# A change to a kernel

A Trainium2 kernel in raw Bass. Each change is traced through the code before it is run; then its result is given, and at the end why.

## The inputs

From the reference program:

~~~python
D_MODEL = 1024
BATCH = 1
SEQ = 512
DEPTH = 2
GRID_W = 64
CTX_LEN = 256
NORM_EPS = 1e-6
ROPE_BASE = 10000.0
N_MOD = 6
MLA_HEADS = 8
MLA_Q_LORA = 384
MLA_KV_LORA = 256
MLA_NOPE = 64
MLA_ROPE = 32
MLA_V = 64
MLA_WIDTH = MLA_HEADS * MLA_V
MLA_SCALE = (MLA_NOPE + MLA_ROPE) ** -0.5
ATTN_Q_BLOCK = 128
POOL_WINDOWS = (2, 4, 8, 16)
POOL_GROUPS = 4
POOL_GROUP_DIM = 128
POOL_WIDTH = POOL_GROUPS * POOL_GROUP_DIM
SWA_Q_HEADS = 8
SWA_KV_HEADS = 2
SWA_HEAD_DIM = 64
SWA_WINDOW = 128
SWA_BLOCK = 128
SWA_WIDTH = SWA_Q_HEADS * SWA_HEAD_DIM
SWA_SCALE = SWA_HEAD_DIM ** -0.5
N_BRANCHES = 3
IN_SPLITS = (MLA_Q_LORA, MLA_KV_LORA, MLA_ROPE, POOL_WIDTH, SWA_Q_HEADS * SWA_HEAD_DIM, SWA_KV_HEADS * SWA_HEAD_DIM, SWA_KV_HEADS * SWA_HEAD_DIM, N_BRANCHES * D_MODEL)
IN_OFFSETS = tuple(sum(IN_SPLITS[:j]) for j in range(len(IN_SPLITS) + 1))
IN_WIDTH = IN_OFFSETS[-1]
N_EXPERTS = 64
TOP_K = 8
N_GROUPS = 8
TOPK_GROUPS = 4
D_EXPERT = 256
D_SHARED = 256
~~~

The reference program's inputs, by name, type and shape:

~~~text
x: float32 [1, 512, 1024]
c: float32 [1, 1024]
ctx: float32 [1, 256, 1024]
c_ctx: float32 [1024]
w_mod: float32 [2, 1024, 6144]
b_mod: float32 [2, 6144]
g_mix: float32 [2, 1024]
g_ffn: float32 [2, 1024]
w_in: float32 [2, 1024, 5024]
g_mla_q: float32 [2, 384]
g_mla_kv: float32 [2, 256]
w_mla_uq: float32 [2, 384, 768]
w_mla_ukv: float32 [2, 256, 1024]
w_pool: float32 [2, 4, 128, 128]
pool_scale: float32 [2, 512]
swa_sink: float32 [2, 8]
w_br_mla: float32 [2, 512, 1024]
w_br_pool: float32 [2, 512, 1024]
w_br_swa: float32 [2, 512, 1024]
w_out: float32 [2, 1024, 1024]
w_router: float32 [2, 1024, 64]
router_bias: float32 [2, 64]
w_exp_gate: float32 [2, 64, 1024, 256]
w_exp_up: float32 [2, 64, 1024, 256]
w_exp_down: float32 [2, 64, 256, 1024]
w_sh_gate: float32 [2, 1024, 256]
w_sh_up: float32 [2, 1024, 256]
w_sh_down: float32 [2, 256, 1024]
g_final: float32 [1024]
~~~

## The kernel

This version passes the check below. Parts that the changes do not touch are left out, as marked.

~~~python
from contextlib import ExitStack
import concourse.bass as bass
from concourse import mybir
F32, F32R, BF16, I32 = mybir.dt.float32, mybir.dt.float32r, mybir.dt.bfloat16, mybir.dt.int32
ALU, ACT, AX = mybir.AluOpType, mybir.ActivationFunctionType, mybir.AxisListType
P = 128
D, DEPTH, SEQ, CTX = 1024, 2, 512, 256
DK = D // P
TOK = CTX + SEQ
NT, CT = TOK // P, CTX // P
EPS = 1e-6
QL, KVL, ROPE, POOLW, SWQ, SWKV = 384, 256, 32, 512, 512, 128
OFF_CQ, OFF_CKV, OFF_U, OFF_QS, OFF_KS, OFF_G = 0, 384, 672, 1184, 1696, 1952
HEADS, NOPE, VD, HD = 8, 64, 64, 64
# ... lines 15 to 18 left out
E, DE, TOPK, GROUPS, KEEP = 64, 256, 8, 8, 4
ROUTED = 2.5
NEG = -1e30
UW = 800
UC, UL = 8, 8 + CTX + 16
# ... lines 24 to 38 stand in the diff
MASK, MASK2 = 640, 512
def active(l):
    return list(range(NT)) if l < DEPTH - 1 else list(range(CT, NT))
def max_blocks(l):
    return (len(active(l)) * P * TOPK + E * (P - 1)) // P
# ... lines 44 to 47 left out
        self.kind, self.args, self.drain, self.slot, self.fill, self.count = kind, args, drain, slot, fill, count
def make_plan():
    jobs, names, panels = [], {}, []
    counts = {"act": 0, "dve": 0}
    def add(kind, *args, drain=None, panel=None):
        if drain is None:
            jobs.append(Job(kind, args, None, None, None, None))
            return
        counts[drain] += 1
        n = counts["act"] + counts["dve"]
        job = Job(kind, args, drain, (n - 1) % 3, n, counts[drain])
        jobs.append(job)
        names[(kind,) + args] = job
        for p in (panel if isinstance(panel, list) else [panel] if panel else []):
            if not panels or all(q[0] != p for q in panels):
                panels.append([p, job])
            for q in panels:
                if q[0] == p:
                    q[1] = job
    def modulation(l, p, *between):
        add("modr", l, p, drain="act", panel=("mod", l, p))
        for kind, args, kw in between:
# ... lines 70 to 102 left out
    for l in range(DEPTH):
        A = active(l)
# ... lines 105 to 150 left out
        for which in ("gt1", "A2", "B2"):
            for s in streams:
                add("bc", l, which, s, drain="act")
        for i, t in enumerate(A):
            add("o", l, t, drain="dve", panel=[("wo", l, 0), ("wo", l, 1)])
            if i:
                add("f", l, A[i - 1], drain="act")
        for s in streams:
            add("bc", l, "gt2", s, drain="act")
        add("f", l, A[-1], drain="act")
# ... lines 161 to 174 stand in the diff
        add("moe", l)
# ... lines 176 to 184 stand in the diff
    with ExitStack() as stack:
        def sb(name, n, dt=F32, rows=P):
            return stack.enter_context(nc.sbuf_tensor(name, [rows, n], dt))
        def sem(name):
            return stack.enter_context(nc.semaphore(name))
# ... lines 190 to 195 left out
        HT = region("region_h", 6144)
        Q = region("region_q", 6144)
        K = region("region_k", 6144)
        VY = region("region_v", 6144)
        C = region("region_c", 4608)
        ring = region("ring", RING * SLOT)
        con = sb("con", NCONST)
        masks = sb("masks", MASK + MASK2, BF16)
        def cst(name, rows=P):
            a, b = CONSTS[name]
            return con[0:rows, a:b]
        ident = cst("ident")
# ... lines 208 to 210 left out
        vecT = sb("vecT", DEPTH * NVEC)
        modT = sb("modT", DEPTH * 96)
        AB = sb("AB", DEPTH * 32)
# ... lines 214 to 230 stand in the diff
        den, rden = sb("den", 16), sb("rden", 16)
        def split_view(name, n):
            return nc.alloc_sbuf_tensor_at(f"{name}_split", [P, n], F32R, offset=start[name])[:]
# ... lines 234 to 281 left out
        BC["gt2", 0], BC["gt2", 1] = BC["gt1", 0], BC["gt1", 1]
        fb = C[:, 0:2048].rearrange("p (a n) -> p a n", a=2)
        junk = C[:, 2048:3072]
# ... lines 285 to 307 stand in the diff
        filled = sem("filled")
        drained = {"act": sem("drained_act"), "dve": sem("drained_dve")}
        s_x, s_xs, s_xr = sem("s_x"), sem("s_xs"), sem("s_xr")
        s_csm, s_css = sem("s_csm"), sem("s_css")
        ssq_ready, var_ready, rstd_ready, xn_ready = sem("ssq_ready"), sem("var_ready"), sem("rstd_ready"), sem("xn_ready")
        pre_ssq, pre_var, pre_rstd, summed = sem("pre_ssq"), sem("pre_var"), sem("pre_rstd"), sem("summed")
        rms_rec, rms_sqrt, cn_ready = sem("rms_rec"), sem("rms_sqrt"), sem("cn_ready")
# ... lines 315 to 322 left out
        w_ready, s_w = sem("w_ready"), [sem("s_w0"), sem("s_w1")]
        sh_silu, sh_ready, s_sh = sem("sh_silu"), sem("sh_ready"), [sem("s_sh0"), sem("s_sh1")]
        setup_dve, s_zero, tab_ready = sem("setup_dve"), sem("s_zero"), sem("tab_ready")
        s_turns = sem("s_turns")
        cT_zero = sem("cT_zero")
        s_row, s_hz, s_acc1, sink_neg = sem("s_row"), sem("s_hz"), sem("s_acc1"), sem("sink_neg")
# ... lines 329 to 338 stand in the diff
            ins.then_inc(chain[e][0], 1)
            eng.wait_ge(chain[e][0], chain[e][1])
        def after(eng, *name):
            j = names[name]
            eng.wait_ge(drained[j.drain], j.count)
        def full(l, kind):
            return l < DEPTH - 1 or kind in ("ckv", "kr", "ks")
        def pview(ps, everything, rows=P):
# ... lines 347 to 364 left out
        def column(l, which, s, k):
            if which in ("A1", "A2"):
                at = l * 32 + (16 if which == "A2" else 0) + 2 * k + s
                return AB[:, at:at + 1]
            at = l * 96 + 2 * (8 * {"sh1": 0, "gt1": 2, "B2": 3, "gt2": 5}[which] + k) + s
            return modT[:, at:at + 1]
# ... lines 371 to 384 left out
        def split_piece(l, i):
            if i < 4:
                key, at = ("ks", l), 512 * i
            else:
                key, at = (("qs", l), 512 * (i - 4)) if i < 12 else (("u", l), 512 * (i - 12))
# ... lines 390 to 415 left out
        block = stack.enter_context(nc.Block())
        def loop_end(eng):
            eng.drain().then_inc(loops_done, 1)
# ... lines 419 to 424 stand in the diff
                at = 0
                for v in (b_mod, g_mix, g_ffn, pool_scale, g_mla_q, g_mla_kv):
                    rows = v.shape[1] // P
                    sp.dma_start(layer_vecs[l][at:at + rows, :], v[l].rearrange("(k p) -> k p", p=P)).then_inc(s_vecs[l], 16)
# ... lines 429 to 472 left out
            def load_panel(n):
                key, _ = panels[n]
# ... lines 475 to 486 left out
            for l in range(1, DEPTH):
                load_vectors(l)
# ... lines 489 to 494 stand in the diff
                load_until(("qs", l))
                sp.wait_ge(filled, names["yT", l, "m", NT - 1].fill)
                sp.dma_start(cs_s, rope_swa).then_inc(s_css, 16)
                load_until(("wo", l, 1))
                sp.wait_ge(filled, names["b", l, 3, 2, 1].fill)
                if l == 0:
                    sp.dma_start(XT[:, 0:CT, :], ctx[0].rearrange("(t p) d -> p t d", p=P)).then_inc(s_xr, 16)
                    sp.dma_start(XT[:, CT:NT, :], x[0].rearrange("(t p) d -> p t d", p=P)).then_inc(s_xr, 16)
                else:
# ... lines 504 to 510 stand in the diff
                    for g, w in enumerate((w_exp_gate, w_exp_up)):
                        sp.dma_start(wgu[s][:, g, :, :].rearrange("p k n -> p (k n)"),
                                     w[l][bass.ds(e, 1), :, :].rearrange("e (p k) n -> (e p) (k n)", p=P))\
                            .then_inc(sl[f"wgu{s}"], 16)
                def load_down(e, s):
                    sp.dma_start(wdn[s].rearrange("p c n -> p (c n)"),
                                 w_exp_down[l][bass.ds(e, 1), :, :].rearrange("e (p c) n -> (e p) (c n)", p=P))\
                        .then_inc(sl[f"wdn{s}"], 16)
                def expert(n):
                    return sp.value_load(tab[0:1, bass.ds(n, 1)], min_val=0, max_val=E - 1)
# ... lines 521 to 538 stand in the diff
                    sp.dma_start(BC["A2", 0], g_final.partition_broadcast(P)).then_inc(s_gfin, 16)
                for i, t in enumerate(A):
                    for a in range(2):
                        sp.dma_start(comb[i][:, a, :], ACC[a][t * P:t * P + P, :]).then_inc(s_comb[i], 16)
# ... lines 543 to 552 left out
        def _(pe):
            mm = nc.tensor.matmul
            def panel(key):
# ... lines 556 to 574 left out
            def weights2(l, what, col, n):
# ... lines 576 to 578 left out
                for k in range(DK):
                    _, at, high = split_piece(l, i0 + k // per)
# ... lines 581 to 583 left out
            def turn(ps, tiles):
                for at, t in tiles:
# ... lines 586 to 645 stand in the diff
            pe.wait_ge(s_con, 16)
            fills = []
            for job in jobs:
# ... lines 649 to 681 left out
                elif kind in ("cq", "ckv", "kr"):
                    l = a[0]
                    col, width, key = {"cq": (0, 384, "cq"), "ckv": (0, 288, "ckv"), "kr": (256, 288, "ckv")}[kind]
                    col += P * a[1] if len(a) > 1 else 0
                    w = chunks(panel((key, l)), DK, width)
                    rows = ROPE if kind == "kr" else P
# ... lines 688 to 881 left out
                elif kind == "tab":
                    after(pe, "end", a[0])
                    mm(ps[0:1, 0:TABN], onesb[0:E, 0:1], Gb[0:E, :], start=True, stop=True)
                    mm(ps[0:1, 128:128 + TABN], nbb[0:E, 0:1], Gb[0:E, :], start=True, stop=True)
                    last = mm(ps[0:1, 256:257], nbb[0:E, 0:1], onesb[0:E, 0:1], start=True, stop=True)
# ... lines 887 to 896 stand in the diff
        def _(act):
            A_ = nc.scalar.activation
# ... lines 899 to 902 left out
            def moe(l):
                sl = L[l]
                act.wait_ge(tab_ready, l + 1)
                n_blocks = act.value_load(tab[0:1, 2 * TABN:2 * TABN + 1], min_val=1, max_val=max_blocks(l))
                def tokens(s, count):
                    act.wait_ge(sl["tr_done"], count)
                    copy(xgT[:, s, 0:4, :], m_tr[:, 0:512].rearrange("p (k s) -> p k s", k=4)).then_inc(sl["xgT_a"], 1)
                def silu(s, count):
                    act.wait_ge(sl["gu_done"], count)
                    A_(s1[:, s, :], m_gu[s][:, 0:DE], ACT.Silu).then_inc(sl["silu_done"], 1)
                act.sem_inc(sl["y_a"], 1)
                tokens(0, 1)
                silu(0, 1)
                tokens(1, 2)
                with act.Fori(0, max_turns(l) // UNROLL) as m:
                    with act.If(UNROLL * m < n_blocks):
                        for r in range(UNROLL):
# ... lines 920 to 925 stand in the diff
                                act.wait_ge(sl[f"scat{1 - s}"], 16 * (UNROLL // 2 * m + r // 2 + 1))
                                copy(yb[:, 1 - s, 0:512], m_y[:, 0:512]).then_inc(sl["y_a"], 1)
            def weights_high(l, i):
                at = loaded(act, gate_key(l, i))
                if i == 0:
                    act.wait_ge(filled, names["yT", l, "s", NT - 1].fill)
# ... lines 932 to 936 left out
            for job in jobs:
# ... lines 938 to 1111 left out
                for i in split_now(kind, a) if kind != "qsp" else ():
                    key, at, high = split_piece(l, i)
# ... lines 1114 to 1120 left out
        def _(dve):
            vec = nc.vector
            tt, ts, stt = vec.tensor_tensor, vec.tensor_scalar, vec.scalar_tensor_tensor
            def link(ins):
                step("dve", dve, ins)
# ... lines 1126 to 1144 left out
            def route(l, t):
# ... lines 1146 to 1174 left out
                link(tt(t3, sc, t2, ALU.mult))
                link(vec.tensor_reduce(total, t3, AX.X, ALU.add))
                link(vec.reciprocal(inv, total))
# ... lines 1178 to 1248 stand in the diff
                    t = A[i]
                    if l < DEPTH - 1:
                        dve.wait_ge(pre_ssq, NT * l + i + 1)
                        inv_mean(ssq[:, t:t + 1], ssq[:, t:t + 1], D).then_inc(pre_var, 1)
# ... lines 1253 to 1259 left out
                for i, t in enumerate(A):
# ... lines 1261 to 1263 left out
                    tt(XT[:, t, :], XT[:, t, :], a[:, 0, :], ALU.add).then_inc(combined, 1)
                    if i:
                        finish(i - 1)
                finish(len(A) - 1)
            vec.memset(cT[:], 0.0).then_inc(cT_zero, 1)
# ... lines 1269 to 1275 stand in the diff
                mine = job.drain == "dve"
                l = a[0] if a else 0
                last = None
                if kind == "mod" and a == (0, 0):
                    dve.wait_ge(ssq_ready, norm_no(l, 0))
                    inv_mean(ssq[:, 0:NT], ssq[:, 0:NT], D).then_inc(var_ready, 1)
# ... lines 1282 to 1382 left out
                elif kind == "PV" and a[2] % HEADS == HEADS - 1:
                    _, br, i = a
# ... lines 1385 to 1400 left out
                elif kind == "b":
                    _, n2, b, cc = a
# ... lines 1403 to 1417 left out
                elif kind == "o":
# ... lines 1419 to 1430 left out
                    inv_mean(ssq[:, t:t + 1], ssq[:, t:t + 1], D).then_inc(var_ready, 1)
                    dve.wait_ge(rstd_ready, norm_no(l, n + 1))
                    if n >= 2:
                        after(dve, "f", l, active(l)[n - 2])
                        dve.wait_ge(s_h[n % 2], store_no(l, n) - 16)
                    fr = fb[:, n % 2, :]
# ... lines 1437 to 1455 stand in the diff
                    link(vec.tensor_reduce(endc[0:E, 8:9], endc[0:E, 1:1 + MAXB], AX.X, ALU.add))
                    last = vec.tensor_copy(nbb[0:E, 0:1], endc[0:E, 8:9])
                elif kind == "end":
                    link(vec.tensor_copy(endc[0:E, 9:10], ps[0:E, 0:1]))
                    last = ts(Gb[0:E, :], cst("iotan", E), endc[0:E, 9:10], None, ALU.is_ge)
# ... lines 1461 to 1467 stand in the diff
                    last = None
# ... lines 1469 to 1479 stand in the diff
                    dve.sem_inc(drained["dve"], 1)
                if kind == "T" and a[1] == "m" and a[2] in HALF:
                    k = HALF.index(a[2])
                    dve.wait_ge(h_high, DK * l + k + 1)
                    tt(h_lo[:, k, :], hT[:, k, :], h_hi[:, k, :], ALU.subtract).then_inc(h_low, 1)
                for i in split_now("S" if kind == "T" else kind, a) if kind in ("T", "qsp") else ():
                    _, at, high = split_piece(l, i)
# ... lines 1487 to 1489 left out
        def _(pool):
            gp = nc.gpsimd
            turns = s_turns
            def link(ins):
                step("pool", pool, ins)
# ... lines 1495 to 1509 left out
            for l in range(DEPTH):
# ... lines 1511 to 1515 left out
                for g in range(4):
# ... lines 1517 to 1528 left out
                    for start, n in ((UL, SEQ), (UC, CTX))[:2 if l < DEPTH - 1 else 1]:
                        for side in range(2):
                            v = w[:, start + side * (n - 8):start + side * (n - 8) + 8]
                            ins = gp.tensor_tensor(v, v, edge[:, side, :], ALU.mult)
                        link(ins)
                    for start, n in ((UL, SEQ), (UC, CTX))[:2 if l < DEPTH - 1 else 1]:
                        ins = gp.tensor_tensor(u[:, start:start + n], w[:, start:start + n], u[:, start:start + n], ALU.subtract)
                    ins.then_inc(pooled, 1)
                    pool.wait_ge(pooled, 4 * l + g + 1)
                for n, t in enumerate(A):
# ... lines 1539 to 1592 stand in the diff
                    a = comb[i]
                    pool.wait_ge(s_comb[i], 32 * (l + 1))
                    gp.tensor_tensor(a[:, 0, :], a[:, 0, :], a[:, 1, :], ALU.add).then_inc(summed, 1)
def constants():
    import numpy as np
    con = np.zeros((P, NCONST), np.float32)
    def put(name, v):
        a, b = CONSTS[name]
        con[:, a:b] = v
    i = np.arange(P)
    put("ident", np.eye(P))
    put("ones", 1.0)
# ... lines 1605 to 1616 stand in the diff
        for j in range(8):
            edges[g, 0, j] = w / (j + w // 2 - max(j - w // 2, 0))
# ... lines 1619 to 1625 stand in the diff
    def rope(dim):
        n = dim // 4
        t = np.arange(SEQ)
        inv = np.float32(10000.0) ** (-np.arange(n, dtype=np.float32) / np.float32(n))
        table = np.zeros((P, 2, SEQ), np.float32)
        for p in range(P):
            part, f = p % dim // n, p % n
            pos = (t // 64 if part < 2 else t % 64).astype(np.float32)
            ang = pos * inv[f]
# ... lines 1635 to 1641 stand in the diff
def kernel(**inputs):
    import numpy as np
    import concourse.bacc as bacc
# ... lines 1645 to 1655 left out
~~~

## The check

Each version is built for the chip and then run in the instruction-level simulator with its race detector on. The run must end, and the outputs must be finite and agree with the reference within bounds. A version can fail by a data race, a semaphore race, a deadlock, NaN or inf, wrong values, a read of memory that it has not written, or a refusal by the build. The simulator fills memory that was never written with NaN and refuses most reads of bytes that still belong to an earlier tile.

## Change 1, to the kernel above

~~~diff
--- before.py
+++ after.py
@@ -24,15 +24,16 @@
 MAXB = TOK // P
 TABN = 120
 UNROLL = 4
+DEPTH_W = 4
+LISTN = E * MAXB
 HROW = D + E
 RING, SLOT = 3, 4096
 NVEC = 73
 V_B, V_GM, V_GF, V_PS, V_GQ, V_GKV = 0, 48, 56, 64, 68, 71
 CONSTS = {}
 _at = 0
-for _name, _n in (("ident", 128), ("ones", 128), ("perm16", 128), ("perm8", 128), ("tri", 128), ("tokid", 3 * NT), ("sel2", 2),
-                  ("thr", MAXB), ("iotan", TABN), ("dummy", 1), ("negdummy", 1), ("edges", 64), ("lower", 64),
-                  ("slot1", TOK)):
+for _name, _n in (("ident", 128), ("ones", 128), ("perm16", 128), ("perm8", 128), ("tri", 128), ("sel2", 2),
+                  ("thr", MAXB), ("iotan", TABN), ("edges", 64), ("lower", 64), ("listbase", E)):
     CONSTS[_name] = (_at, _at + _n)
     _at += _n
 NCONST = _at
@@ -161,14 +162,14 @@
         for t in A:
             add("r", l, t, drain="act", panel=("router", l))
         for i, t in enumerate(A):
-            if i == len(A) - 1:
-                for u in A:
-                    add("pos", l, u, drain="dve")
+            add("sg", l, t, drain="dve", panel=("shgu", l))
+            if i < len(A) - 1:
+                add("pos", l, t, drain="dve")
+            if i == len(A) - 2:
+                add("pos", l, A[-1], drain="dve")
                 add("cnt", l, drain="dve")
                 add("end", l, drain="dve")
                 add("tab", l, drain="dve")
-                add("first", l)
-            add("sg", l, t, drain="dve", panel=("shgu", l))
             for u in A[i - 1:i] + (A[-1:] if i == len(A) - 1 else []):
                 add("sT", l, u, drain="act")
                 add("sd", l, u, drain="act", panel=("shd", l))
@@ -176,9 +177,11 @@
     return jobs, names, panels
 def build(nc, x, c, ctx, c_ctx, w_mod, b_mod, g_mix, g_ffn, w_in, g_mla_q, g_mla_kv, w_mla_uq, w_mla_ukv, w_pool,
           pool_scale, swa_sink, w_br_mla, w_br_pool, w_br_swa, w_out, w_router, router_bias, w_exp_gate, w_exp_up,
-          w_exp_down, w_sh_gate, w_sh_up, w_sh_down, g_final, consts, mask, rope_mla, rope_swa, out):
+          w_exp_down, w_sh_gate, w_sh_up, w_sh_down, g_final, consts, mask, rope_mla, rope_swa,
+          choice, nobody, out):
     H = nc.dram_tensor("h_rows", [TOK + P, HROW], F32, kind="Internal").ap()
     ACC = [nc.dram_tensor(f"acc{i}", [TOK + P, D], F32, kind="Internal").ap() for i in range(2)]
+    LISTS = [nc.dram_tensor(f"slot_list{l}", [P * LISTN, 1], I32, kind="Internal").ap() for l in range(DEPTH)]
     XS = nc.dram_tensor("x_saved", [TOK, D], F32, kind="Internal").ap()
     jobs, names, panels = make_plan()
     panel_no = {p[0]: n for n, p in enumerate(panels)}
@@ -214,17 +217,19 @@
         ssq, rstd = sb("ssq", 8), sb("rstd", 8)
         zero = sb("zero", 256)
         scores = sb("scores", NT * E)
-        posm = sb("posm", NT * E)
+        key = sb("key", 3 * E)
+        over = sb("over", E * (MAXB - 1))
+        best = sb("best", 8)
+        place = sb("place", NT * 8, I32)
+        choices = sb("choices", NT * 8, I32)
         rt = sb("rt", 6 * E)
         rsm = sb("rsm", 64)
         Mb = sb("Mb", NT * E, BF16)
-        onesb, trib, tokb = sb("onesb", P, BF16), sb("trib", P, BF16), sb("tokb", 3 * NT, BF16)
+        onesb, trib = sb("onesb", P, BF16), sb("trib", P, BF16)
         nbb, Gb = sb("nbb", 2, BF16), sb("Gb", TABN, BF16)
         endc = sb("endc", 16)
         tab = sb("tab", 2 * TABN + 8, I32, 1)
-        idx = sb("idx", 4, I32)
-        idxf = sb("idxf", 2)
-        pcol = sb("pcol", 3)
+        idx_in, idx_out = sb("idx_in", 4, I32), sb("idx_out", 2, I32)
         bias = sb("bias", DEPTH * E)
         sink = sb("sink", 2 * DEPTH * HEADS)
         mx, nb = sb("mx", 4), sb("nb", 32)
@@ -285,23 +290,23 @@
         otmp = C[:, 3072:4096]
         Wt = rt[:, 4 * E:6 * E].rearrange("p (a n) -> p a n", a=2)
         tabf = rt[0:1, 0:2 * TABN + 8]
-        xg = C[:, 0:2 * HROW].rearrange("p (a n) -> p a n", a=2)
+        xg = [w[:, HROW * i:HROW * i + HROW] for w in (C, HT) for i in range(2)]
         s1 = C[:, 2176:2688].rearrange("p (a n) -> p a n", a=2)
         hb = C[:, 2688:3200].rearrange("p (a n) -> p a n", a=2)
         hTb = C[:, 3200:3712].rearrange("p (a n) -> p a n", a=2)
-        oh = C[:, 3712:4480].bitcast(BF16).rearrange("p (a t s) -> p a t s", a=2, t=NT)
+        slots = C[:, 3712:3712 + LISTN].bitcast(I32)
         xgT = Q[:, 0:2048].rearrange("p (a k s) -> p a k s", a=2, k=DK)
         yb = Q[:, 2048:4096].rearrange("p (a n) -> p a n", a=2)
-        WSL = [K, VY]
+        WSL = [K, VY, ring[:, 0:6144], ring[:, 6144:12288]]
         wgu = [w[:, 0:4096].rearrange("p (g k n) -> p g k n", g=2, k=DK) for w in WSL]
         wdn = [w[:, 4096:6144].rearrange("p (c n) -> p c n", c=2) for w in WSL]
-        comb = [w[:, 2048 * i:2048 * i + 2048].rearrange("p (a n) -> p a n", a=2) for w in WSL for i in range(3)]
+        comb = [w[:, 2048 * i:2048 * i + 2048].rearrange("p (a n) -> p a n", a=2) for w in WSL[0:2] for i in range(3)]
         PS = stack.enter_context(nc.psum_tensor("ps", [P, 4096], F32))
         slot = [PS[:, 1024 * i:1024 * i + 1024] for i in range(3)]
         OB = [PS[:, 3072:3584], PS[:, 3584:4096]]
         m_gu = [PS[:, 0:512], PS[:, 512:1024]]
         m_tr, m_y = PS[:, 1024:2048], PS[:, 2048:3072]
-        m_h, m_i = PS[:, 3072:3328], PS[:, 3584:3587]
+        m_h = PS[:, 3072:3328]
         s_con, s_vec, s_mask = sem("s_con"), sem("s_vec"), sem("s_mask")
         s_vecs = [sem(f"s_vecs{l}") for l in range(DEPTH)]
         s_panel = [sem(f"s_panel{i}") for i in range(RING)]
@@ -329,10 +334,12 @@
         s_comb, combined, s_out = [sem(f"s_comb{i}") for i in range(NT)], sem("combined"), sem("s_out")
         s_gfin, fin_ready = sem("s_gfin"), sem("fin_ready")
         loops_done, layer_done = sem("loops_done"), sem("layer_done")
-        L = [{n: sem(f"{n}_{l}") for n in ("wgu0", "wgu1", "wdn0", "wdn1", "gu_done", "tr_done", "hT_done", "idx_done",
-                                             "dn_done", "silu_done", "h_ready", "xgT_a", "xgT_b", "hT_ev", "idx_ready",
-                                             "oh_ready", "y_a", "y_b", "gat0", "gat1", "scat0", "scat1", "idx_copied", "idx_low")}
+        L = [{n: sem(f"{n}_{l}") for n in ("wgu0", "wgu1", "wgu2", "wgu3", "wdn0", "wdn1", "wdn2", "wdn3",
+                                             "gu_done", "tr_done", "hT_done", "dn_done", "silu_done", "h_ready",
+                                             "xgT_a", "xgT_b", "hT_ev", "y_a", "y_b", "gat0", "gat1", "gat2", "gat3",
+                                             "scat0", "scat1", "listed", "list_in", "slots_ready")}
              for l in range(DEPTH)]
+        s_choice, s_empty, placed = sem("s_choice"), sem("s_empty"), sem("placed")
         chain = {e: [sem(f"chain_{e}"), 0] for e in ("act", "dve", "pool")}
         def step(e, eng, ins):
             chain[e][1] += 1
@@ -419,6 +426,7 @@
         @block.sync
         def _(sp):
             sp.dma_start(con[:], consts).then_inc(s_con, 16)
+            sp.dma_start(choices[:], choice).then_inc(s_choice, 16)
             sp.dma_start(vecs[0:8, :], c.rearrange("a (k p) -> (a k) p", p=P)).then_inc(s_vec, 16)
             sp.dma_start(vecs[8:16, :], c_ctx.rearrange("(k p) -> k p", p=P)).then_inc(s_vec, 16)
             def load_vectors(l):
@@ -489,6 +497,8 @@
             load_until(("mod", 0, 3))
             sp.dma_start(mask_in, mask).then_inc(s_mask, 16)
             for l in range(DEPTH):
+                sp.dma_start(LISTS[l].rearrange("(p n) a -> p (n a)", p=P), nobody).then_inc(s_empty, 16)
+            for l in range(DEPTH):
                 A = active(l)
                 sp.dma_start(cs_m, rope_mla).then_inc(s_csm, 16)
                 load_until(("uq", l))
@@ -504,7 +514,12 @@
                     sp.dma_start(XT[:, CT:NT, :], XS[CTX:TOK, :].rearrange("(t p) d -> p t d", p=P)).then_inc(s_xr, 16)
                 load_until(("shd", l))
                 sl = L[l]
+                def store_shared(n):
+                    after(sp, "sd", l, A[n])
+                    sp.dma_start(ACC[0][A[n] * P:A[n] * P + P, :], yb[:, n % 2, :]).then_inc(s_sh[n % 2], 16)
                 sp.wait_ge(filled, names["o", l, A[-1]].fill)
+                for n in range(len(A) - 2):
+                    store_shared(n)
                 sp.wait_ge(tab_ready, l + 1)
                 n_blocks = sp.value_load(tab[0:1, 2 * TABN:2 * TABN + 1], min_val=1, max_val=max_blocks(l))
                 def load_gate_up(e, s):
@@ -521,18 +536,24 @@
                 for n in range(2):
                     load_gate_up(expert(n), n)
                     load_down(expert(n), n)
-                sp.wait_ge(sl["gu_done"], 1)
-                load_gate_up(expert(2), 0)
+                sp.wait_ge(sl["listed"], 16 * TOPK * len(A))
+                sp.dma_start(slots, LISTS[l].rearrange("(p n) a -> p (n a)", p=P)).then_inc(sl["list_in"], 16)
+                for n in (len(A) - 2, len(A) - 1):
+                    store_shared(n)
+                sp.wait_ge(filled, names["sd", l, A[-1]].fill)
+                for n in range(2, DEPTH_W):
+                    load_gate_up(expert(n), n)
+                    load_down(expert(n), n)
                 with sp.Fori(0, max_turns(l) // UNROLL) as m:
                     with sp.If(UNROLL * m < n_blocks):
                         for r in range(UNROLL):
-                            n, s = UNROLL * m + r + 1, (r + 1) % 2
-                            with sp.If(n + 2 < n_blocks):
+                            n = UNROLL * m + r
+                            with sp.If(n + DEPTH_W < n_blocks):
+                                e = expert(n + DEPTH_W)
                                 sp.wait_ge(sl["gu_done"], n + 1)
-                                load_gate_up(expert(n + 2), s)
-                            with sp.If(n + 1 < n_blocks):
-                                sp.wait_ge(sl["dn_done"], n)
-                                load_down(expert(n + 1), 1 - s)
+                                load_gate_up(e, r)
+                                sp.wait_ge(sl["dn_done"], n + 1)
+                                load_down(e, r)
                 loop_end(sp)
                 sp.wait_ge(loops_done, 5 * (l + 1))
                 if l == DEPTH - 1:
@@ -586,60 +607,47 @@
                     last = nc.tensor.transpose(ps[0:t.shape[1], at:at + t.shape[0]], t, ident[0:t.shape[0], 0:t.shape[0]])
                 return last
             tiles_done = [0]
-            def moe(l, part):
+            def moe(l):
                 sl = L[l]
                 pe.wait_ge(tab_ready, l + 1)
                 n_blocks = pe.value_load(tab[0:1, 2 * TABN:2 * TABN + 1], min_val=1, max_val=max_blocks(l))
-                A = active(l)
-                def slots_of(n, count):
-                    pe.wait_ge(sl["oh_ready"], count)
-                    for i, t in enumerate(A):
-                        last = mm(m_i, oh[:, n % 2, t, :], tokb[:, 3 * t:3 * t + 3], start=i == 0, stop=i == len(A) - 1)
-                    last.then_inc(sl["idx_done"], 1)
                 def turn_tokens(s, gathered):
                     pe.wait_ge(sl[f"gat{s}"], gathered)
-                    v = xg[:, s, 0:D].rearrange("s (p k) -> s k p", k=DK)
+                    v = xg[s][:, 0:D].rearrange("s (p k) -> s k p", k=DK)
                     turn(m_tr, [(k * P, v[:, k, :]) for k in range(DK)]).then_inc(sl["tr_done"], 1)
-                def gate_up(s, turns, n):
-                    pe.wait_ge(sl[f"wgu{s}"], 32 * turns)
+                def gate_up(w, turns, n):
+                    s = w % 2
+                    pe.wait_ge(sl[f"wgu{w}"], 32 * turns)
                     pe.wait_ge(sl["xgT_a"], n + 1)
                     pe.wait_ge(sl["xgT_b"], n + 1)
                     for k in range(DK):
-                        last = mm(m_gu[s], xgT[:, s, k, :], wgu[s][:, :, k, :], start=k == 0, stop=k == DK - 1)
+                        last = mm(m_gu[s], xgT[:, s, k, :], wgu[w][:, :, k, :], start=k == 0, stop=k == DK - 1)
                     last.then_inc(sl["gu_done"], 1)
                 def turn_hidden(s, n):
                     pe.wait_ge(sl["h_ready"], n + 1)
                     hv = hb[:, s, :].rearrange("s (p c) -> s c p", c=2)
                     turn(m_h, [(cc * P, hv[:, cc, :]) for cc in range(2)]).then_inc(sl["hT_done"], 1)
-                if part == "first":
-                    slots_of(0, 1)
-                    pe.wait_ge(sl["idx_ready"], 1)
-                    slots_of(1, 2)
-                    return
                 turn_tokens(0, 16)
                 gate_up(0, 1, 0)
                 turn_tokens(1, 16)
-                slots_of(2, 3)
                 turn_hidden(0, 0)
                 with pe.Fori(0, max_turns(l) // UNROLL) as m:
                     with pe.If(UNROLL * m < n_blocks):
                         for r in range(UNROLL):
-                            n, s = UNROLL * m + r + 1, (r + 1) % 2
-                            half = UNROLL // 2 * m
+                            n, s, w, before = UNROLL * m + r + 1, (r + 1) % 2, (r + 1) % UNROLL, r
                             with pe.If(n < n_blocks):
-                                gate_up(s, half + (r + 1) // 2 + 1, n)
-                                turn_tokens(1 - s, 16 * (half + (r + 2) // 2 + 1))
-                                pe.wait_ge(sl["idx_ready"], n + 2)
-                                slots_of(r + 1, n + 3)
+                                gate_up(w, m + (r + 1) // UNROLL + 1, n)
+                            with pe.If(n + 1 < n_blocks):
+                                turn_tokens((r + 2) % UNROLL, 16 * (m + (r + 2) // UNROLL + 1))
                             with pe.If(n <= n_blocks):
-                                pe.wait_ge(sl[f"wdn{1 - s}"], 16 * (half + r // 2 + 1))
+                                pe.wait_ge(sl[f"wdn{before}"], 16 * (m + 1))
                                 pe.wait_ge(sl["hT_ev"], n)
                                 pe.wait_ge(sl["y_a"], n)
                                 pe.wait_ge(sl["y_b"], n)
                                 for side in range(2):
                                     for cc in range(2):
                                         last = mm(m_y[:, 512 * side:512 * side + 512], hTb[:, 1 - s, cc * P:cc * P + P],
-                                                  wdn[1 - s][:, cc, 512 * side:512 * side + 512], start=cc == 0, stop=cc == 1)
+                                                  wdn[before][:, cc, 512 * side:512 * side + 512], start=cc == 0, stop=cc == 1)
                                 last.then_inc(sl["dn_done"], 1)
                             with pe.If(n < n_blocks):
                                 turn_hidden(s, n)
@@ -887,10 +895,8 @@
                 elif kind == "moe":
                     for before in fills[-3:]:
                         pe.wait_ge(drained[before.drain], before.count)
-                    moe(a[0], "turns")
+                    moe(a[0])
                     loop_end(pe)
-                elif kind == "first":
-                    moe(a[0], "first")
                 if job.drain:
                     last.then_inc(filled, 1)
         @block.scalar
@@ -920,6 +926,7 @@
                             n, s = UNROLL * m + r + 1, (r + 1) % 2
                             with act.If(n < n_blocks):
                                 silu(s, n + 1)
+                            with act.If(n + 1 < n_blocks):
                                 tokens(1 - s, n + 2)
                             with act.If(n <= n_blocks):
                                 act.wait_ge(sl["dn_done"], n)
@@ -1178,71 +1185,56 @@
                 if n >= 2:
                     dve.wait_ge(s_w[n % 2], store_no(l, n) - 16)
                 ts(Wt[:, n % 2, :], t3, inv, ROUTED, ALU.mult, ALU.mult).then_inc(w_ready, 1)
-            def moe(l, part):
+            def place_tokens(l, t, ps):
+                M, (base, u, b) = Mb[:, t * E:t * E + E], (key[:, i * E:i * E + E] for i in range(3))
+                n = active(l).index(t)
+                a, _ = CONSTS["thr"]
+                levels = con[:, a + 1:a + MAXB].unsqueeze(1).broadcast_to([P, E, MAXB - 1])
+                past = over[:].rearrange("p (e k) -> p e k", e=E)
+                stt(base, ps[:, 0:E], float(LISTN), cst("listbase"), ALU.mult, ALU.add)
+                link(tt(past, ps[:, 0:E].unsqueeze(2).broadcast_to([P, E, MAXB - 1]), levels, ALU.is_gt))
+                vec.tensor_reduce(b, past, AX.X, ALU.add).then_inc(drained["dve"], 1)
+                dve.wait_ge(drained["dve"], names["pos", l, t].count)
+                link(stt(u, b, 1.0 - P * LISTN, base, ALU.mult, ALU.add))
+                link(tt(u, u, M, ALU.mult))
+                link(vec.max(best[:], u))
+                ts(place[:, 8 * n:8 * n + 8], best[:], -1.0, None, ALU.add).then_inc(placed, 1)
+            def moe(l):
                 sl = L[l]
-                A = active(l)
-                a0 = A[0]
                 n_blocks = dve.value_load(tab[0:1, 2 * TABN:2 * TABN + 1], min_val=1, max_val=max_blocks(l))
-                def one_hot(n, s):
-                    e = dve.value_load(tab[0:1, bass.ds(n, 1)], min_val=0, max_val=E - 1)
-                    b = dve.value_load(tab[0:1, bass.ds(n + TABN, 1)], min_val=0, max_val=MAXB - 1)
-                    a, _ = CONSTS["slot1"]
-                    slots = con[:, bass.ds(a + b * P, P)].unsqueeze(1).broadcast_to([P, len(A), P])
-                    rows = posm[:, a0 * E:NT * E].rearrange("p (t e) -> p t e", e=E)[:, :, bass.ds(e, 1)]
-                    tt(oh[:, s, a0:NT, :], slots, rows.broadcast_to([P, len(A), P]), ALU.is_equal)\
-                        .then_inc(sl["oh_ready"], 1)
-                    return e
-                def take_index(count, i4):
-                    dve.wait_ge(sl["idx_done"], count)
-                    vec.tensor_copy(pcol[:], m_i).then_inc(sl["idx_copied"], 1)
-                    dve.wait_ge(sl["idx_copied"], count)
-                    stt(idxf[:, 0:1], pcol[:, 2:3], cst("negdummy"), pcol[:, 0:1], ALU.mult, ALU.add)\
-                        .then_inc(sl["idx_low"], 1)
-                    dve.wait_ge(sl["idx_low"], count)
-                    stt(idx[:, i4:i4 + 1], idxf[:, 0:1], cst("dummy"), pcol[:, 1:2], ALU.add, ALU.add)\
-                        .then_inc(sl["idx_ready"], 1)
                 def tokens(s, count):
                     dve.wait_ge(sl["tr_done"], count)
                     vec.tensor_copy(xgT[:, s, 4:8, :], m_tr[:, 512:1024].rearrange("p (k s) -> p k s", k=4))\
                         .then_inc(sl["xgT_b"], 1)
-                def hidden(s, n):
+                def hidden(s, w, n):
                     e = dve.value_load(tab[0:1, bass.ds(n, 1)], min_val=0, max_val=E - 1)
                     dve.wait_ge(sl["silu_done"], n + 1)
-                    stt(hb[:, s, :], s1[:, s, :], xg[:, s, bass.ds(e + D, 1)], m_gu[s][:, DE:2 * DE],
+                    stt(hb[:, s, :], s1[:, s, :], xg[w][:, bass.ds(e + D, 1)], m_gu[s][:, DE:2 * DE],
                         ALU.mult, ALU.mult).then_inc(sl["h_ready"], 1)
                 def turned_hidden(s, n):
                     dve.wait_ge(sl["hT_done"], n + 1)
                     vec.tensor_copy(hTb[:, s, :], m_h).then_inc(sl["hT_ev"], 1)
-                if part == "first":
-                    one_hot(0, 0)
-                    one_hot(1, 1)
-                    take_index(1, 0)
-                    take_index(2, 1)
-                    one_hot(2, 0)
-                    return
+                dve.wait_ge(sl["list_in"], 16)
+                ts(slots, slots, 3, None, ALU.logical_shift_right).then_inc(sl["slots_ready"], 1)
                 dve.sem_inc(sl["y_b"], 1)
                 tokens(0, 1)
-                hidden(0, 0)
+                hidden(0, 0, 0)
                 tokens(1, 2)
-                take_index(3, 2)
                 turned_hidden(0, 0)
-                one_hot(3, 1)
                 with dve.Fori(0, max_turns(l) // UNROLL) as m:
                     with dve.If(UNROLL * m < n_blocks):
                         for r in range(UNROLL):
                             n, s = UNROLL * m + r + 1, (r + 1) % 2
                             with dve.If(n < n_blocks):
-                                hidden(s, n)
+                                hidden(s, (r + 1) % UNROLL, n)
+                            with dve.If(n + 1 < n_blocks):
                                 tokens(1 - s, n + 2)
-                                dve.wait_ge(sl[f"scat{s}"], 16 * (UNROLL // 2 * m + (r + 1) // 2 + 1))
-                                take_index(n + 3, (r + 3) % 4)
                             with dve.If(n <= n_blocks):
                                 dve.wait_ge(sl["dn_done"], n)
                                 dve.wait_ge(sl[f"scat{1 - s}"], 16 * (UNROLL // 2 * m + r // 2 + 1))
                                 vec.tensor_copy(yb[:, 1 - s, 512:1024], m_y[:, 512:1024]).then_inc(sl["y_b"], 1)
                             with dve.If(n < n_blocks):
                                 turned_hidden(s, n)
-                                one_hot(n + 3, 1 - s)
             def combine(l):
                 A = active(l)
                 def finish(i):
@@ -1269,7 +1261,6 @@
             dve.wait_ge(s_con, 16)
             vec.tensor_copy(onesb[:], cst("ones"))
             vec.tensor_copy(trib[:], cst("tri"))
-            vec.tensor_copy(tokb[:], cst("tokid"))
             vec.memset(zero[:], 0.0).then_inc(s_zero, 1)
             for job in jobs:
                 kind, a, ps = job.kind, job.args, slot[job.slot] if job.drain else None
@@ -1437,19 +1428,17 @@
                     link(stt(fr, XT[:, t, :], rstd[:, t:t + 1], BC["A2", s], ALU.mult, ALU.mult))
                     tt(fr, fr, BC["B2", s], ALU.add).then_inc(f_ready, 1)
                 elif kind == "r":
-                    if a[1] < NT - 2:
+                    if active(l).index(a[1]) < 2:
                         route(l, a[1])
                 elif kind == "sg":
                     n = active(l).index(a[1])
                     dve.wait_ge(sh_silu, n + 1 + (NT if l else 0))
                     last = tt(hb[:, n % 2, :], s1[:, n % 2, :], ps[:, DE:2 * DE], ALU.mult)
-                    last.then_inc(drained["dve"], 1)
-                    last = None
-                    if n < 2:
-                        route(l, NT - 2 + n)
                 elif kind == "pos":
-                    t = a[1]
-                    last = tt(posm[:, t * E:t * E + E], ps[:, 0:E], Mb[:, t * E:t * E + E], ALU.mult)
+                    place_tokens(l, a[1], ps)
+                    n = active(l).index(a[1])
+                    if n + 2 < len(active(l)):
+                        route(l, active(l)[n + 2])
                 elif kind == "cnt":
                     link(vec.tensor_copy(endc[0:E, 0:1], ps[0:E, 0:1]))
                     link(ts(endc[0:E, 1:1 + MAXB], cst("thr", E), endc[0:E, 0:1], None, ALU.is_lt))
@@ -1461,7 +1450,8 @@
                 elif kind == "tab":
                     ts(tabf[0:1, 0:TABN], ps[0:1, 0:TABN], float(E - 1), None, ALU.min)
                     link(tt(tabf[0:1, TABN:2 * TABN], cst("iotan", 1), ps[0:1, 128:128 + TABN], ALU.subtract))
-                    ts(tabf[0:1, TABN:2 * TABN], tabf[0:1, TABN:2 * TABN], float(MAXB - 1), None, ALU.min)
+                    link(ts(tabf[0:1, TABN:2 * TABN], tabf[0:1, TABN:2 * TABN], float(MAXB - 1), None, ALU.min))
+                    stt(tabf[0:1, TABN:2 * TABN], tabf[0:1, 0:TABN], float(MAXB), tabf[0:1, TABN:2 * TABN], ALU.mult, ALU.add)
                     link(vec.tensor_copy(tabf[0:1, 2 * TABN:2 * TABN + 1], ps[0:1, 256:257]))
                     last = vec.tensor_copy(tab[0:1, 0:2 * TABN + 1], tabf[0:1, 0:2 * TABN + 1])
                     last.then_inc(drained["dve"], 1)
@@ -1469,11 +1459,9 @@
                     dve.wait_ge(drained["dve"], job.count)
                     dve.sem_inc(tab_ready, 1)
                 elif kind == "moe":
-                    moe(l, "turns")
+                    moe(l)
                     loop_end(dve)
                     combine(l)
-                elif kind == "first":
-                    moe(l, "first")
                 if last is not None:
                     last.then_inc(drained["dve"], 1)
                 elif kind in ("krp", "qrp", "qsp", "ksp"):
@@ -1539,54 +1527,61 @@
                     pool.wait_ge(f_ready, n + 1 + (NT if l else 0))
                     pool.dma_start(H[t * P:t * P + P, 0:D], fb[:, n % 2, :]).then_inc(s_h[n % 2], 16)
                     pool.dma_start(ACC[1][t * P:t * P + P, :].rearrange("p (a n) -> p a n", a=4), zr).then_inc(s_acc1, 16)
+                pool.wait_ge(s_choice, 16)
+                pool.wait_ge(s_empty, 16 * DEPTH)
                 for n, t in enumerate(A):
                     pool.wait_ge(w_ready, n + 1 + (NT if l else 0))
                     pool.dma_start(H[t * P:t * P + P, D:HROW], Wt[:, n % 2, :]).then_inc(s_w[n % 2], 16)
-                for n, t in enumerate(A[:-2]):
-                    after(pool, "sd", l, t)
-                    pool.dma_start(ACC[0][t * P:t * P + P, :], yb[:, n % 2, :]).then_inc(s_sh[n % 2], 16)
+                    pool.wait_ge(placed, n + 1 + (NT if l else 0))
+                    for j in range(TOPK):
+                        at = bass.IndirectOffsetOnAxis(ap=place[:, 8 * n + j:8 * n + j + 1], axis=0)
+                        pool.indirect_dma_start(LISTS[l], at, choices[:, 8 * t + j:8 * t + j + 1], None)\
+                            .then_inc(sl["listed"], 16)
                 for s in range(2):
                     for q in (s_h, s_w):
                         pool.wait_ge(q[s], store_no(l, len(A) - 2 + s))
-                def gather(s, i4, count):
-                    pool.wait_ge(sl["idx_ready"], count)
+                pool.wait_ge(tab_ready, l + 1)
+                n_blocks = pool.value_load(tab[0:1, 2 * TABN:2 * TABN + 1], min_val=1, max_val=max_blocks(l))
+                def column(n):
+                    return pool.value_load(tab[0:1, bass.ds(n + TABN, 1)], min_val=0, max_val=LISTN - 1)
+                def gather(w, n, free=None):
+                    at = column(n)
+                    if free is not None:
+                        pool.wait_ge(sl["h_ready"], free)
+                    link(gp.tensor_copy(idx_in[:, w:w + 1], slots[:, bass.ds(at, 1)]))
                     pool.sem_inc(turns, 1)
-                    pool.indirect_dma_start(xg[:, s, :], None, H, bass.IndirectOffsetOnAxis(ap=idx[:, i4:i4 + 1], axis=0),
-                                           bounds_check=TOK - 1, oob_is_err=False).then_inc(sl[f"gat{s}"], 16)
-                def add_block(s, i4, k, before):
+                    pool.indirect_dma_start(xg[w], None, H, bass.IndirectOffsetOnAxis(ap=idx_in[:, w:w + 1], axis=0),
+                                            bounds_check=TOK - 1, oob_is_err=False).then_inc(sl[f"gat{w}"], 16)
+                def add_block(s, k, before):
+                    at = column(k)
+                    pool.wait_ge(sl[f"scat{s}"], 16 * (before + 1))
+                    link(gp.tensor_copy(idx_out[:, s:s + 1], slots[:, bass.ds(at, 1)]))
                     pool.wait_ge(sl["y_a"], k + 2)
                     pool.wait_ge(sl["y_b"], k + 2)
-                    pool.wait_ge(sl[f"scat{s}"], 16 * (before + 1))
                     pool.sem_inc(turns, 1)
-                    pool.indirect_dma_start(ACC[s], bass.IndirectOffsetOnAxis(ap=idx[:, i4:i4 + 1], axis=0),
+                    pool.indirect_dma_start(ACC[s], bass.IndirectOffsetOnAxis(ap=idx_out[:, s:s + 1], axis=0),
                                             yb[:, s, :], None, compute_op=ALU.add).then_inc(sl[f"scat{s}"], 16)
-                for s in range(2):
-                    gather(s, s, s + 1)
-                for n in (len(A) - 2, len(A) - 1):
-                    after(pool, "sd", l, A[n])
-                    pool.dma_start(ACC[0][A[n] * P:A[n] * P + P, :], yb[:, n % 2, :]).then_inc(s_sh[n % 2], 16)
+                pool.wait_ge(sl["slots_ready"], 1)
+                for w in range(2):
+                    gather(w, w)
+                pool.wait_ge(filled, names["sd", l, A[-1]].fill)
+                for w in range(2, UNROLL):
+                    gather(w, w)
                 for s in range(2):
                     pool.wait_ge(s_sh[s], store_no(l, len(A) - 2 + s))
                 pool.wait_ge(s_acc1, 16 * (NT + (len(A) if l else 0)))
                 for s in range(2):
                     pool.dma_start(ACC[s][TOK:TOK + P, :].rearrange("p (a n) -> p a n", a=4), zr).then_inc(sl[f"scat{s}"], 16)
-                pool.wait_ge(tab_ready, l + 1)
-                n_blocks = pool.value_load(tab[0:1, 2 * TABN:2 * TABN + 1], min_val=1, max_val=max_blocks(l))
-                pool.wait_ge(sl["h_ready"], 1)
-                gather(0, 2, 3)
                 with pool.Fori(0, max_turns(l) // UNROLL) as m:
                     with pool.If(UNROLL * m < n_blocks):
                         for r in range(UNROLL):
                             n, s = UNROLL * m + r + 1, (r + 1) % 2
-                            with pool.If(n < n_blocks):
-                                pool.wait_ge(sl["h_ready"], n + 1)
-                                gather(s, (r + 3) % 4, n + 3)
+                            with pool.If(n + 3 < n_blocks):
+                                gather(r, n + 3, n)
                             with pool.If(n <= n_blocks):
-                                add_block(1 - s, r, n - 1, UNROLL // 2 * m + r // 2)
+                                add_block(1 - s, n - 1, UNROLL // 2 * m + r // 2)
                 pool.wait_ge(sl["scat0"], 16 * ((n_blocks + 1) // 2) + 16)
                 pool.wait_ge(sl["scat1"], 16 * (n_blocks // 2) + 16)
-                pool.wait_ge(sl["gat0"], 16 * ((n_blocks + 1) // 2) + 16)
-                pool.wait_ge(sl["gat1"], 16 * (n_blocks // 2) + 16)
                 pool.sem_inc(turns, 1)
                 loop_end(pool)
                 for i, t in enumerate(A):
@@ -1605,12 +1600,9 @@
     put("perm16", (i[:, None] ^ 16) == i[None, :])
     put("perm8", (i[:, None] ^ 8) == i[None, :])
     put("tri", i[:, None] <= i[None, :])
-    put("tokid", np.stack([np.stack([i, np.full(P, P * t), np.ones(P)], 1) for t in range(NT)], 1).reshape(P, -1))
     put("thr", P * np.arange(MAXB))
     put("sel2", i[:, None] % 32 == np.arange(2)[None, :])
     put("iotan", np.arange(TABN))
-    put("dummy", (TOK + i)[:, None])
-    put("negdummy", -(TOK + i)[:, None])
     edges = np.ones((4, 2, 8))
     for g in range(4):
         w = 2 << g
@@ -1619,7 +1611,10 @@
             edges[g, 1, j] = w / (min(w // 2, 8 - j) + w // 2)
     put("edges", edges.reshape(1, -1))
     put("lower", (np.arange(8)[None, :] < np.arange(8)[:, None]).reshape(1, -1))
-    put("slot1", 1 + np.arange(TOK))
+    put("listbase", MAXB * np.arange(E) - LISTN + 1)
+    token = P * np.arange(NT)[None, :, None] + i[:, None, None]
+    choice = (TOPK * token + np.arange(TOPK)).reshape(P, NT * TOPK).astype(np.int32)
+    nobody = np.broadcast_to((TOPK * (TOK + i)).astype(np.int32)[:, None], (P, LISTN))
     prev = np.where(i[None, :] >= i[:, None], 0.0, -NEG)
     nxt = np.where(i[None, :] <= i[:, None], 0.0, -NEG)
     mask = np.concatenate([prev, np.zeros((P, P)), nxt, np.zeros((P, CTX)), prev, np.zeros((P, 3 * P))], 1)
@@ -1635,7 +1630,8 @@
             table[p, 0] = np.cos(ang)
             table[p, 1] = np.sin(ang) * (-1 if part % 2 == 0 else 1)
         return table
-    return {"consts": con, "mask": mask.astype(np.float32), "rope_mla": rope(ROPE), "rope_swa": rope(HD)}
+    return {"consts": con, "mask": mask.astype(np.float32), "rope_mla": rope(ROPE), "rope_swa": rope(HD),
+            "choice": choice, "nobody": nobody}
 _INS = ['x', 'c', 'ctx', 'c_ctx', 'w_mod', 'b_mod', 'g_mix', 'g_ffn', 'w_in', 'g_mla_q', 'g_mla_kv', 'w_mla_uq',
         'w_mla_ukv', 'w_pool', 'pool_scale', 'swa_sink', 'w_br_mla', 'w_br_pool', 'w_br_swa', 'w_out', 'w_router',
         'router_bias', 'w_exp_gate', 'w_exp_up', 'w_exp_down', 'w_sh_gate', 'w_sh_up', 'w_sh_down', 'g_final']
~~~

### Trace

1. The diff, hunk by hunk.
 - Constants: `DEPTH_W = 4`, `LISTN = E * MAXB` = 64*6 = 384. `tokid`, `dummy`, `negdummy`, `slot1` go; `listbase` comes.
 - Plan: `sg` moves ahead of `pos`; `cnt`, `end`, `tab` follow the last `pos` at i = len(A)-2; job `first` goes.
 - DRAM: `LISTS[l]`, [49152, 1] I32; inputs `choice`, `nobody`.
 - SBUF: `key`, `over`, `best`, `place`, `choices`, `idx_in`, `idx_out` come; `posm`, `tokb`, `idx`, `idxf`, `pcol` go.
 - Views: `xg` is four buffers over C and HT, `slots` is C[3712:4096], `WSL` gains two ring halves.
 - Semaphores: wgu0-3, wdn0-3, gat0-3, `listed`, `list_in`, `slots_ready`, `s_choice`, `s_empty`, `placed`.
 - SP: empties the lists, stores the shared output, loads the list, prefetches four experts.
 - PE, ACT: slot matmuls go, guards added. DVE: `place_tokens`, shorter `moe`. Pool: scatters to the lists, gathers and scatter-adds through `slots`.
 - `constants()`: new arrays, two new outputs.

2. List arithmetic. `listbase` is 6e - 384 + 1. With rank p (1-based, inclusive `tri`), base = 384p + 6e - 383, and b counts the levels 128..640 below p, so b = floor((p-1)/128). Then u = base + b(1 - 49152), and place = u - 1 = 384(p-1-128b) + 6e + b. That is row (p-1) mod 128, column 6e + b of a [128, 384] list. For p = 1, e = 0, u = 1, so a chosen entry is positive and an unchosen one is 0. The maximum is 49152, exact in fp32. `vec.max(best[:], u)` yields eight values, and TOPK = 8 makes all eight positive and distinct. The table's second half becomes 6e + b with b the block within the expert, the same column.

3. Does slot j of `place` carry the right choice? The choice value is 8*token + j, and `logical_shift_right` by 3 recovers the token whatever j is. `nobody` gives TOK + i after the shift, the dummy row. The shift works on int32 raw bits, exact by the Trainium skill's VectorE operand page on raw-bit mode. Its immediate 3 must reach the lane as a raw integer; passing int 3 with int32 operands suits that.

4. Operands inside `place_tokens`. `stt(base, ps, ...)` and `tt(past, ps broadcast, levels)` each have one PSUM input and one SBUF input, legal by the PSUM page. `past` is E*(MAXB-1) = 320 elements, shape [128,64,5], and `over` has 320. `levels` is con[:, a+1:a+6], five values 128..640. `con` is loaded under `s_con`, waited for by DVE.
 The first `stt` is not linked, but the linked `tt` follows it: does u's read of base wait for base? The link's wait is on the `tt`, and the following `tensor_reduce` raises `drained["dve"]`, waited for at `names["pos", l, t].count`. DVE completes in FIFO order, so base has landed by then. The same wait covers b.
 The generator unpacking `(key[...] for i in range(3))` gives base, u, b in order.

5. Drain counts on DVE. `pos` sets `last` to None after incrementing inside `place_tokens`, once per job. After `last = None` at the head, `last` stays None and the branch `elif kind in ("krp", ...)` does not take `pos`. One increment results. `sg` now leaves `last` and gets one increment at the foot. `r` drains on act. `tab` raises explicitly and has `last = None`. Counts agree.
 A worry: `route(l, active(l)[n+2])` runs in `pos` n. Its `Mb` feeds PE's `pos` n+2, two jobs later.

6. Does the PE deadlock on route order? The plan for len(A) = 6 is sg0 pos0 sg1 [sT0 sd0] pos1 ... sg4 pos4 pos5 cnt end tab sT3 sd3 sg5 sT4 sd4 sT5 sd5. Routes: tokens 0 and 1 in `r`, 2 in pos0, 3 in pos1, 4 in pos2, 5 in pos3. PE `pos` t needs M for tokens up to t: pos2 needs the route in pos0, pos5 needs pos3's. All precede. `cnt` needs every M, also ready.
 The `route` internals wait on `s_w[n % 2]` with store_no - 16 when n >= 2. Pool must have issued w store n-2. Pool's loop does w store n, then waits `placed` n+1, then eight scatters. Store 0 needs `w_ready` 1, from the `r` phase. Route 2 in pos0 runs after place 0. Store 0 is issued before the `placed` wait, so route 2 proceeds. For route 3 the pool must issue store 1, which needs placed >= 1, done in pos0. No cycle.

7. How does `route` see scores for all A? `r` jobs come earlier and `scores` holds NT*E, so a delayed read is covered. With l = 1, A = 2..5; the old test a[1] < 4 and the new index < 2 agree there. `rt` is the scratch of `route` and `Wt`, and `tabf` is rt[0:1, 0:248] at cols below 4E = 256, while `Wt` sits at 256 up. `tabf` is written after all routes.

8. Shared-expert buffers: `sg` writes hb[n%2] and `sT` transposes it. The order sg(n) then sT(n-1) is unchanged; `sg` 5's reuse of hb[1] follows sT3, which the plan places before it. In the old plan sg5 preceded nothing else. sg n needs sT n-2 filled: sT(n-2) stands before sg(n) on PE, and PE's sg is in slot order; `ps` fill of sg n after sT n-2 means the matmul order implies it. Good.
 `yb[n%2]` for sd n needs the store of n-2: ACT's unprinted wait on `s_sh`. SP now issues it through `store_shared`, n = 0..3, after `filled` of the last `o`.

9. Can SP block the pipeline? SP order: `load_until(("shd", l))`, shared stores 0..3, `tab_ready`, expert loads 0 and 1, `listed`, list load, stores 4 and 5, `sd` last fill, loads 2 and 3. sd4 needs yb[0], stored by sd2's store, issued. sd5 needs sd3's, issued after sd3 drains. sd3 is ahead of sd4. `listed` waits for pool only, not for sd4. No cycle.
 Panels: `load_panel` recycles the ring, and loads 2 and 3 overwrite ring columns 0 to 12288, all RING*SLOT = 3*4096. `filled` of sd5 is the last fill of the layer before `moe`, and PE fills complete in order, so no panel reads remain. `load_until(("shd", l))` stops at the layer's last panel, and any panel loaded after that comes after `loops_done`.

10. Next: does a layer-1 panel prefetch lie in the ring when experts 2 and 3 land? `load_until` stops at its named key, and `shd` is the last new panel of layer l, since `sd` closes the plan and `shgu` comes first.
 `load_panel` waits only on the old panel's last job, in unprinted lines. At the next layer it overwrites expert weights; SP passed `loops_done`, and PE's drain precedes that.

11. Weight buffers K and VY, loaded for experts 0 and 1 after `tab_ready`, as formerly. Loop semaphores: `wgu{w}` turn m needs 32(m+1); loads for block n+4 go to buffer r where n = 4m + r. PE gate_up at n = 4m+r+1 uses w = (r+1)%4, count m + (r+1)//4 + 1. For r = 3, m = 0: n = 4, w = 0, 32*2. That is SP's load for n = 0, e = 4. Right. SP waits gu_done n+1 and dn_done n+1, needing block n finished.
 Do two loads share one semaphore in flight? The next load on buffer r follows dn_done, which PE passed after waiting for wgu and wdn.

12. Few blocks. Total assignments are 512*8 = 4096 at least, so at least 32 blocks; expert(3) and gathers to n = 3 are real, `min_val=1` notwithstanding. Tail gathers guarded by n + 3 < n_blocks with n = 4m+r+1: loads block n+3 into buffer (n+3)%4 = r. Right. It waits `h_ready` n: hidden n-1 has read xg[(n-1)%4] = xg[r]. PE's transposes of block n-1 precede that. PE turn_tokens of block n+1 is guarded n+1 < n_blocks, with buffer (r+2)%4 and count m + (r+2)//4 + 1: block 4m+r+2. Right.
 ACT and DVE `tokens` carry the same guard, so counts match.

13. Pool within the loop: the gather of n+3 waits for h_ready n, `idx_in[w]` is rewritten: was the earlier gather on it done? h_ready n follows PE's gat wait. `idx_out[s]` is rewritten after scat{s}, 16*(before+1), the earlier scatter complete. `link` steps the pool chain inside a `Fori`.

14. That chain is the open question. `step` increments a Python count once per Python call and emits `eng.wait_ge(chain, constant)`. Inside the loop body `link` is emitted 8 times, with constants c+1..c+8. On trip m = 1 the semaphore already stands at c+8 when the wait for c+1 runs, so the wait passes at once and orders nothing. After at least 32 blocks, about 8 trips run, so this is not rare.
 On trip 1, `gp.tensor_copy(idx_in[:, w:w+1], ...)` is followed by a satisfied wait, `pool.sem_inc(turns, 1)`, and `indirect_dma_start` reading `idx_in`. Does something else order it? The `h_ready` wait precedes the copy. `sem_inc` on `turns` is a sequencer operation, which by the PSUM page does not signal completion of an earlier engine instruction. For the gather nothing else lies between.

15. Could the chain be made loop-safe elsewhere? `link` on pool is `step("pool", pool, ins)` and the printed tail is exactly `ins.then_inc(chain[e][0], 1)` and `eng.wait_ge(chain[e][0], chain[e][1])`; only the `chain[e][1] += 1` stands above. No reset appears. The old code used loop-relative waits such as `dve.wait_ge(sl["idx_copied"], count)` with count = n + 3 inside the loop, and no `link` there.
 Layer 1 too: counts then lag far behind, so pool `link`s after the loop, pooling included, are satisfied early. The pooling step carries multi-stage Pool tensor operations needing these waits.

16. What the fault shows as: an SBUF read of `idx_in` by the DMA unordered with the Pool write, caught by the race detector. Whether same-queue DMA issue counts as ordered after a Pool compute write is answered by the code's own need for `link` there, and the GPSIMD page states that completion only gates what waits on the semaphore. A wait that stale increments satisfy could also be labelled a semaphore race, yet one engine makes all increments in order, so the memory pair is the plainer report.

17. Remaining places. `HT` as xg[2], xg[3]: the gathers wait for `filled` of sd5, after the shgu reads of HT. `slots` C[3712:4096] overlays `otmp`, whose use ended with the `o` jobs. xg[0], xg[1] end at 2176, where `s1` starts.

18. Forecast: the worst finding is `link` within `pool.Fori`, certain from the second trip of layer 0; everything else traced closes. The first report is expected as a data race on `idx_in` or `idx_out`.

Verdict before the run: it fails with a data race (chance of passing: 13 in 100).

### Result

The version failed with a data race.

~~~text
RaceCondition: Single-core race (core 0)
READ(idx_in) without proper synchronization with prior op WRITE(idx_in) which is Pool instruction #145, but this READ is only synchronized with Pool instructions through #143.
Prior Instruction I-14720 :  PL TensorCopy out=[dt.int32@idx_in_set:[[4, 128], [1, 1]]] in=[dt.int32@region_c_set:R[Pool_tmp_14725][[4608, 128], [1, 1]]]  update:S[chain_pool]++1
Current Instruction I-14731 :  PL DMACopy out=[dt.float32@region_c_set:[[4608, 128], [1, 1088]]] in=[dt.float32@h_rows_set:[[1088, 896], [1, 1088]], dt.int32@idx_in_set:[[4, 128], [1, 1]], R[Pool_val_767_14729]] queue=qPoolDynamic mode=Copy oob_is_err=False cce_op=AluOpType.bypass single_packet=False ant_dge_precooked=False  update:S[gat0_0]+=16
~~~

## Trying a fix

Step 14 found this: the literal count in `link` orders nothing after the first trip. The message's WRITE is I-14720, Pool #145, raising `chain_pool`; its READ is the gather I-14731 into `region_c`, raising `gat0_0`. Counts following block numbers also cover `idx_out` and layer 1's stale chain.

~~~diff
--- before.py
+++ after.py
@@ -338,5 +338,6 @@
                                              "gu_done", "tr_done", "hT_done", "dn_done", "silu_done", "h_ready",
                                              "xgT_a", "xgT_b", "hT_ev", "y_a", "y_b", "gat0", "gat1", "gat2", "gat3",
-                                             "scat0", "scat1", "listed", "list_in", "slots_ready")}
+                                             "scat0", "scat1", "listed", "list_in", "slots_ready",
+                                             "in_copied", "out_copied")}
              for l in range(DEPTH)]
         s_choice, s_empty, placed = sem("s_choice"), sem("s_empty"), sem("placed")
@@ -1549,5 +1550,6 @@
                     if free is not None:
                         pool.wait_ge(sl["h_ready"], free)
-                    link(gp.tensor_copy(idx_in[:, w:w + 1], slots[:, bass.ds(at, 1)]))
+                    gp.tensor_copy(idx_in[:, w:w + 1], slots[:, bass.ds(at, 1)]).then_inc(sl["in_copied"], 1)
+                    pool.wait_ge(sl["in_copied"], n + 1)
                     pool.sem_inc(turns, 1)
                     pool.indirect_dma_start(xg[w], None, H, bass.IndirectOffsetOnAxis(ap=idx_in[:, w:w + 1], axis=0),
@@ -1556,5 +1558,6 @@
                     at = column(k)
                     pool.wait_ge(sl[f"scat{s}"], 16 * (before + 1))
-                    link(gp.tensor_copy(idx_out[:, s:s + 1], slots[:, bass.ds(at, 1)]))
+                    gp.tensor_copy(idx_out[:, s:s + 1], slots[:, bass.ds(at, 1)]).then_inc(sl["out_copied"], 1)
+                    pool.wait_ge(sl["out_copied"], k + 1)
                     pool.wait_ge(sl["y_a"], k + 2)
                     pool.wait_ge(sl["y_b"], k + 2)
~~~

Gathers run for blocks 0, 1, 2 and onward without a gap, so copy n brings `in_copied` to n + 1; `add_block` does the same for k. Each DMA then follows its own copy on every trip, and the pool chain is again used only in straight code. The cost is four semaphores. A fault after the first trip, hidden until now, is the main risk. Chance of passing: 72 in 100.

The patched version passed the check.

The run confirms the cause and the patch: each of the two kinds of copy raises a semaphore of its own, and the count awaited after it grows with the block number, so the fault is cured. No order beyond that of `link` on the first trip is added, and no overlap or part of the change is given up. The printed lines show no other `link` in a `Fori`. No run tested the `out_copied` hunk alone, and the patched version was not run on a chip.

## Why change 1 failed

Where a semaphore only rises from trip to trip, a wait inside a repeated body orders the instruction of its own trip only if its count grows with the trip; a count fixed at build time is met by the increments of earlier trips. The rule that decides comes from the code of `step`. Before the change the pool loop held no `link`: its gathers waited for `idx_ready` with counts taken from the loop index.

The Trainium skill's GPSIMD page says consecutive Pool instructions are no barrier between the Q7 cores, and a DMA issued from that queue reads indices that other cores wrote; whether a chip would read them stale is not shown here.

The trace in hindsight. Step 14 decided it, with 15 confirming the body of `step`.

Step 5: "two jobs later" is false; from `pos` 0 to `pos` 2 it is six jobs (`sg`, `pos`, `sT`, `sd`, `sg`, `pos`). Nor does `pos` set `last` to None: its branch never assigns `last`, which keeps the None from the head of the loop.
Step 6: "sg1 [sT0 sd0] pos1" is false; the plan adds `sg1`, `pos1`, then `sT0`, `sd0`.
Step 8: "In the old plan sg5 preceded nothing else" is false; `sT4`, `sd4`, `sT5`, `sd5` followed it.
Step 11: "The next load on buffer r follows dn_done" is false for the gate and up weights; `load_gate_up(e, r)` stands before the wait for `dn_done` and follows `gu_done` alone, which PE raises after its wait for `wgu{w}`, so the answer to the step's question stays the same.
Step 14: "about 8 trips" is the least for layer 1; layer 0 has 768 × 8 = 6144 assignments, so at least 48 blocks and 12 trips.

Steps 8, 10 and 17 rest in part on left-out lines. The first result settles step 16's doubt: the checker does not take issue order on Pool as ordering. No run tested step 15's remark on layer 1's later links by itself. The patched version has no `link` in the loop, so neither the stale wait nor the lagging count is left.

To carry over. When an instruction is moved into a `Fori` and ordered by a helper such as `link`, check whether the awaited count is a build-time constant, for unless the semaphore is reset between trips, it has already reached that count on the second trip.
